# A change to a kernel

A Trainium2 kernel in raw Bass. Each change is traced through the code before it is run; then its result is given, and at the end why.

## The inputs

From the reference program:

~~~python
D_MODEL = 1024
BATCH = 1
SEQ = 256
DEPTH = 1
CHUNK = 64
GLA_HEADS = 4
GLA_DK = 64
GLA_DV = 128
GLA_GATE_RANK = 16
GLA_TAU = 16.0
ATT_HEADS = 8
ATT_DH = 64
IDX_HEADS = 8
IDX_DH = 32
TOPK_MAX = 256
Q_BLOCK = CHUNK
REL_BUCKETS = 32
REL_MAX_DIST = 128
N_GROUPS = 4
EXPERTS_PER_GROUP = 8
N_EXPERTS = N_GROUPS * EXPERTS_PER_GROUP
EXPERT_TOPK = 2
D_EXPERT = 128
EPS = 1e-6
GLA_QK_W = GLA_HEADS * GLA_DK
GLA_V_W = GLA_HEADS * GLA_DV
ATT_W = ATT_HEADS * ATT_DH
IDX_Q_W = IDX_HEADS * IDX_DH
SPLITS = (GLA_QK_W, GLA_QK_W, GLA_V_W, GLA_V_W, GLA_GATE_RANK, ATT_W, ATT_W, ATT_W, IDX_Q_W, IDX_DH, IDX_HEADS, D_MODEL, D_MODEL)
D_IN = 2 * GLA_QK_W + 2 * GLA_V_W + GLA_GATE_RANK + 3 * ATT_W + IDX_Q_W + IDX_DH + IDX_HEADS + 2 * D_MODEL
HEAD_DIM = 64
N_HEADS_FOX = 8
N_HEADS_DIL = 8
D_FOX = N_HEADS_FOX * HEAD_DIM
D_DIL = N_HEADS_DIL * HEAD_DIM
D_MIX = D_FOX + D_DIL
D_PROJ = 3 * D_FOX + 3 * D_DIL + N_HEADS_FOX
BLOCK = 128
ROPE_THETA = 10000.0
NEG = -1e30
def setup_inputs(seed=0):
    out = dict(first_inputs(seed))
    for name, value in second_inputs(seed + 1).items():
        if name != "x":
            out[name + "_2"] = value
    return out
def setup_inputs(seed=0):
    import zlib
    import numpy as np
    out = dict(_drawn_inputs(seed))
    spreads = {}
    factors = {'g_gla': 3.052,
     'g_q': 8.0,
     'g_k': 4.145,
     'b_re': 8.0,
     'q_norm_fox_2': 4.034,
     'q_norm_dil_2': 3.678,
     'k_norm_dil_2': 3.412,
     'out_norm_fox_2': 10.774,
     'out_norm_dil_2': 11.099,
     'b_router_group_2': 15.439,
     'b_router_expert_2': 27.009,
     'norm_ffn_2': 5.396}
    for name, (base, spread) in spreads.items():
        noise = np.random.default_rng([zlib.crc32(name.encode()), seed]).standard_normal(out[name].shape)
        drawn = base * np.exp(spread * noise) if base else spread * noise
        out[name] = jnp.asarray(drawn.astype(out[name].dtype))
    for name, factor in factors.items():
        out[name] = (out[name] * factor).astype(out[name].dtype)
    return out
~~~

## The kernel

This version passes the check below. Parts that the changes do not touch are left out, as marked.

~~~python
from contextlib import ExitStack
import numpy as np
import concourse.bass as bass
from concourse import mybir
F32 = mybir.dt.float32
I32 = mybir.dt.int32
ALU = mybir.AluOpType
ACT = mybir.ActivationFunctionType
AX = mybir.AxisListType
P = 128
T, D = 256, 1024
TT = T // P
# ... lines 13 to 20 left out
NE, NG, EPG = 32, 4, 8
NR_COLS = NG + NE
F1, F2 = 128, 512
EPS = 1e-6
NEG = -1e30
PICKED = -3e38
NEVER = 3e38
SLOTS = 32
NOWHERE = 4 * T
EG = 4
NGRP = NE // EG
RING = 6
SLOT = 4096
QA, KA, VA, RA, AL, QB, KB, VB, QI, KI, WI, GA, GB = (
    0, 256, 512, 1024, 1536, 1552, 2064, 2576, 3088, 3344, 3376, 3384, 4408)
R_MIX, R_FFN, R_MIX2, R_FFN2, R_OFOX, R_ODIL, R_GLA, R_GQ, R_GK, R_FQ, R_FK = (
    0, 8, 16, 24, 32, 36, 40, 41, 42, 43, 44)
NROWS = 45
C_ID, C_AFTER, C_BEFORE, C_ONES, C_UPTO, C_IOTA, C_CHUNK, C_COS, C_SIN, C_TOK, C_FOLD, C_ADM = (
# ... lines 40 to 45 left out
def shape_constants():
    c = np.zeros((P, NCONST1), np.float32)
    i, j = np.arange(P)[:, None], np.arange(P)[None, :]
    c[:, C_ID:C_ID + P] = i == j
    c[:, C_AFTER:C_AFTER + P] = (i > j) & (i // CHUNK == j // CHUNK)
# ... lines 51 to 57 stand in the diff
    inv = (1.0 / np.power(np.float32(10000.0), np.arange(0, DH, 2, dtype=np.float32) / np.float32(DH))).astype(np.float32)
    t, s = np.arange(T)[:, None], np.arange(T)[None, :]
    ang = np.arange(T, dtype=np.float32)[:, None] * inv[None, :]
# ... lines 61 to 82 left out
def program(nc, a, out):
    with ExitStack() as ctx:
# ... lines 85 to 90 left out
        x_sb = xx[:, 0:TT * D].rearrange("p (t d) -> p t d", t=TT)
        xnT = xx[:, TT * D:SLOT].rearrange("p (k t) -> p k t", k=KD)
# ... lines 93 to 96 left out
        b_route = sb("b_route", [P, 2, NR_COLS])
# ... lines 98 to 101 left out
        posm = sb("posm", [P, TT, NE + 2 * EG])
# ... lines 103 to 169 left out
        junk = [kb3(12, TT, D), xs]
        lg = [kb(at, TT * NR_COLS).rearrange("p (t n) -> p t n", t=TT) for at in (20, 16)]
        sel = [kb(at, TT * NE).rearrange("p (t n) -> p t n", t=TT) for at in (21, 16.5)]
        route_g = [kb(at, TT * 2 * 16).rearrange("p (t i n) -> p t i n", t=TT, i=2) for at in (22, 16.75)]
        route_e = [kb(at, TT * 2 * 40).rearrange("p (t i n) -> p t i n", t=TT, i=2) for at in (23, 17)]
        route_m = [kb(at, TT * 2 * 8).rearrange("p (t i n) -> p t i n", t=TT, i=2) for at in (24, 17.75)]
        route_t = [kb(at, TT * NG).rearrange("p (t n) -> p t n", t=TT) for at in (25, 17.875)]
        rows = kb(72, P)
        ps = ctx.enter_context(nc.psum_tensor("ps", [P, 8 * 512], F32))
        def bank(b, n=512, o=0):
            return ps[:, b * 512 + o:b * 512 + o + n]
# ... lines 181 to 198 left out
        s_dve = sem("dve_step")
# ... lines 200 to 208 left out
        s_sq = sem("norm_sums")
        s_ms = sem("means")
        s_rt = sem("roots")
        s_xs = sem("norm_scaled")
        s_rs = sem("norm_factors")
        s_ntp = sem("norm_transposed")
# ... lines 215 to 258 left out
        s_fo = sem("forget_product_out")
# ... lines 260 to 268 left out
        s_xn = sem("residual_added")
# ... lines 270 to 277 left out
        s_rl = sem("router_logits")
        s_rexp_in = sem("router_exp_in")
        s_rexp = sem("router_exp")
        s_sel = sem("routed")
        s_cnt = sem("expert_counts")
        s_pos = sem("route_positions")
# ... lines 284 to 309 left out
        ident = const[:, C_ID:C_ID + P]
        ones = const[:, C_ONES:C_ONES + P]
# ... lines 312 to 325 left out
        S_BLK2 = S_MOE1 - 7
        CH2_WO = 6
# ... lines 328 to 334 stand in the diff
        TURNS1, TURNS2 = 3 * NGRP // RING, 3 * NE // RING
        ORDER2 = [(j, kind) for j in range(EG) for kind in "gud"]
# ... lines 337 to 346 left out
        def _(sp):
            sp.dma_start(const[:, C_ID:C_ID + P], a["shape_const"][:, C_ID:C_ID + P]).then_inc(s_id, 16)
            for tt in range(TT):
                sp.dma_start(x_sb[:, tt, :], a["x"][0][tt * P:(tt + 1) * P, :]).then_inc((s_x, s_x1)[tt], 16)
# ... lines 351 to 391 left out
            first = [sp.alloc_register(f"sp_first{b}") for b in (0, 1)]
# ... lines 393 to 415 left out
            q1 = sp.snap(sp.snap(done) * TURNS1)
# ... lines 417 to 422 left out
            def load_moe2(n, g, s, q):
                j, kind = ORDER2[n]
                e = g * EG + j if isinstance(g, int) else sp.snap(g * EG + j)
# ... lines 426 to 432 stand in the diff
            for n in (2, 0, 1, 3, 4):
                load_moe2(n, 0, FIRST2[n], q1)
            sp.wait_ge(s_fsc, 8)
# ... lines 436 to 454 stand in the diff
                    for n in range(12):
                        load_moe2(n, g, LOOP2 + n, q)
# ... lines 457 to 461 left out
            sp.dma_start(out[:, 0:512].rearrange("(t p) d -> p t d", p=P), x_sb[:, :, 0:512]).then_inc(s_out, 16)
# ... lines 463 to 470 stand in the diff
        x_rstd = stat[:, 174:176]
        m8 = stat[:, 112:120]
        m16 = stat[:, 112:128].rearrange("p (t n) -> p t n", t=TT)
# ... lines 474 to 525 left out
        N_SMALL = 16 * len(SMALL)
        NTP0 = (0, 4, 12, 16)
# ... lines 528 to 533 stand in the diff
            elif m % 2 == 1:
                eng.wait_ge(s_xn, 2 * (m - 1) + 2 * tt + 2)
# ... lines 536 to 539 left out
        def _(pool):
# ... lines 541 to 550 left out
            for tt in range(TT):
                nk = P * (tt + 1)
                pool.wait_ge(s_mask, tt + 1)
                pool.tensor_tensor(bm[tt], bm[tt], pick_mask[:, tt:tt + 1, 0:nk].broadcast_to([P, AH, nk]),
                                   ALU.add).then_inc(s_bm, 1)
# ... lines 556 to 609 left out
        def _(act):
            act.dma_start(gcol[:, 0:KD], a["g_mix"][0].rearrange("(p k) -> p k", p=P)).then_inc(s_gain, 16)
            def root(n):
                act.wait_ge(s_ms, n)
                act.activation(st_r, st_a, ACT.Sqrt).then_inc(s_rt, 1)
            def warm_root(i):
                act.activation(warm[:, 1 + i:2 + i], warm[:, 0:1], ACT.Sqrt)
            def out_sums(i, tt, normalised):
                act.wait_ge(s_on, normalised)
                act.activation(junk_o[i][:, tt, :], o_tm[i][:, tt, :], ACT.Square,
                               accum_out=st_a[:, 2 * i + tt:2 * i + tt + 1]).then_inc(s_osq, 1)
# ... lines 621 to 625 left out
            def both_attentions():
                for i in range(8 + 1):
                    if i < 8:
                        tt, m = PAIRS[i]
                        nk = NKV[tt]
                        for e in range(2):
# ... lines 632 to 634 left out
                            act.activation(p, p, ACT.Exp, scale=-1.0, bias=negmax[:, c:c + 1],
                                           accum_out=rsum[:, c:c + 1]).then_inc(s_fex, 1)
# ... lines 637 to 643 left out
                    if i < 8:
                        for e in range(2):
# ... lines 646 to 648 left out
                            act.activation(p, p, ACT.Exp, scale=-1.0, bias=d_negmax[:, c:c + 1],
                                           accum_out=d_rsum[:, c:c + 1]).then_inc(s_dex, 1)
# ... lines 651 to 653 left out
            def norm(m, row):
# ... lines 655 to 659 left out
                def squares():
                    for tt in range(TT):
                        x_ready(act, m, tt)
                        act.activation((junk[0] if m == 0 else junk2)[:, tt, :], x_sb[:, tt, :], ACT.Square,
                                       accum_out=st_a[:, tt:tt + 1]).then_inc(s_sq, 1)
# ... lines 665 to 668 left out
                for k in (4, 5, 6, 7) if m == 0 else (0, 1, 4, 5):
                    act.wait_ge(s_ntp, NTP0[m] + k // 2 + 1)
                    act.activation((x_T if m == 0 else xnT)[:, k, :], bank(norm_bank(m) + k // 2, T, (k % 2) * T), ACT.Copy,
                                   scale=gcol[:, row + k:row + k + 1]).then_inc(s_nev_a, 1)
                if m > 0:
                    squares()
                    root(ROOTS[f"x{m}"])
# ... lines 676 to 690 stand in the diff
                if m == 1:
                    for tt in range(TT):
                        act.wait_ge(s_xs, 3 + tt)
                        act.dma_start(xs_dram[tt * P:(tt + 1) * P, :], xs[:, tt, :]).then_inc(s_xd, 16)
            def sparse_attention():
                for i in range(8 + 1):
                    if i < 8:
                        tt, m = PAIRS[i]
                        nk = NKV[tt]
                        for e in range(2):
# ... lines 701 to 703 left out
                            act.activation(p, p, ACT.Exp, scale=-1.0, bias=negmax[:, c:c + 1],
                                           accum_out=rsum[:, c:c + 1]).then_inc(s_ex, 1)
                    if i >= 1:
# ... lines 707 to 710 left out
                        act.activation(two(probT, nw), two(bank(2 * (i % 2)), nw), ACT.Copy).then_inc(s_pT, 1)
            def moe(b):
# ... lines 713 to 726 left out
                def group2(n):
                    for j in range(EG):
                        u1 = act.snap(n * EG + (j + 1))
                        gate(u1, j)
                        if j == 0:
                            act.wait_ge(s_ptp[1], act.snap(n + 1))
                            act.wait_ge(s_scat, act.snap(n * EG + 2))
                            act.activation(pick_T2[:, 0:2 * T], bank(4), ACT.Copy).then_inc(s_pkT[1], 1)
# ... lines 735 to 795 left out
            for n in range(3):
# ... lines 797 to 799 left out
                if n == 0:
                    act.wait_ge(s_go, 1)
                    for i in range(2):
                        act.activation(og.rearrange("p t (n i e) -> p t n i e", n=2, i=2)[:, :, :, i],
                                       bank(6 + i).rearrange("p (t n e) -> p t n e", t=TT, n=2),
                                       ACT.Copy).then_inc(s_gog, 1)
                    root(ROOTS["gla"])
                if n == 1:
                    act.wait_ge(s_gtp, 1)
                    act.activation(gla_T, tiles4(4), ACT.Copy, scale=gcol[:, R_GLA:R_GLA + 1]).then_inc(s_gT, 1)
            act.wait_ge(s_mask, 2)
            act.wait_ge(s_htp, 1)
            act.activation(qT, tiles4(4), ACT.Copy, scale=gcol[:, R_GQ:R_GQ + 1]).then_inc(s_hT_a, 1)
            sparse_attention()
            act.wait_ge(s_otp, 1)
            act.activation(att_T, tiles4(4), ACT.Copy).then_inc(s_oT, 1)
# ... lines 816 to 819 left out
            act.activation(lg[0], lg[0], ACT.Exp).then_inc(s_rexp, 1)
            moe(0)
# ... lines 822 to 828 stand in the diff
                if n == 0:
                    act.wait_ge(s_fz, 2)
# ... lines 831 to 835 left out
                if n == 1:
                    act.wait_ge(s_fc, 1)
                    act.wait_ge(s_clr, 64)
                    for p0, e in ((96, 0), (32, 1)):
                        act.activation(aug_l2[p0:p0 + AH, e],
                                       bank(4, T)[p0:p0 + AH].unsqueeze(1).broadcast_to([AH, AH // 2, T]),
                                       ACT.Copy).then_inc(s_aug, 1)
# ... lines 843 to 870 left out
        def _(dve):
            done = [0]
            def step(ins):
                done[0] += 1
                ins.then_inc(s_dve, 1)
                dve.wait_ge(s_dve, done[0])
            def note(ins):
                done[0] += 1
                ins.then_inc(s_dve, 1)
            def rstd(name, n, width):
                dve.tensor_scalar(st_a, st_a, 4.0 / width, 4 * EPS, ALU.mult, ALU.add).then_inc(s_ms, 1)
                dve.wait_ge(s_rt, ROOTS[name])
                dve.wait_ge(s_ms, ROOTS[name])
                step(dve.reciprocal(st_y, st_r))
                step(dve.tensor_tensor(st_z, st_a, st_y, ALU.mult))
                step(dve.scalar_tensor_tensor(out=st_z, in0=st_z, scalar=-1.0, in1=st_y, op0=ALU.mult, op1=ALU.mult))
                step(dve.scalar_tensor_tensor(out=st_y, in0=st_z, scalar=3.0, in1=st_y, op0=ALU.add, op1=ALU.mult))
            def norm(m, row):
                if m == 0:
# ... lines 890 to 894 left out
                    dve.wait_ge(s_sq, 2)
# ... lines 896 to 900 left out
                    dve.tensor_copy(x_rstd, st_y[:, 0:TT]).then_inc(s_diag, 1)
# ... lines 902 to 904 left out
                    for k in (0, 4):
                        dve.tensor_tensor(xnT[:, k:k + 4, :], x_T[:, k:k + 4, :],
                                          bank(5, T).unsqueeze(1).broadcast_to([P, 4, T]), ALU.mult).then_inc(s_xs, 1)
# ... lines 908 to 911 left out
                for k in (2, 3, 6, 7):
                    dve.wait_ge(s_ntp, NTP0[m] + k // 2 + 1)
                    dve.tensor_scalar(xnT[:, k, :], bank(norm_bank(m) + k // 2, T, (k % 2) * T), gcol[:, row + k:row + k + 1], None,
                                      ALU.mult).then_inc(s_nev_d, 1)
                if m > 0:
# ... lines 917 to 935 stand in the diff
                rstd(name, g, n)
                xv = x.rearrange("p (g n) -> p g n", n=n)
                return dve.tensor_tensor(xv, xv, st_y[:, 0:g].unsqueeze(2).broadcast_to([P, g, n]), ALU.mult)
            def sparse_attention(beside):
                for i in range(8):
# ... lines 941 to 945 left out
                    for e in range(2):
                        c = 8 * tt + 2 * m + e
                        dve.tensor_tensor_reduce(out=prob[i % 2][:, e * T:e * T + nk], in0=bank(4 + e, nk),
                                                 in1=bm[tt][:, 2 * m + e, :], scale=-1.0, scalar=NEVER, op0=ALU.add,
                                                 op1=ALU.min, accum_out=negmax[:, c:c + 1]).then_inc(s_lg, 1)
# ... lines 951 to 979 left out
            def both_attentions():
                for i in range(8):
# ... lines 982 to 986 left out
                    for e in range(2):
                        c = 8 * tt + 2 * m + e
                        dve.tensor_tensor_reduce(out=f_prob[i % 2][:, e * T:e * T + nk], in0=bank(4, nk, e * T),
                                                 in1=const2[:, C2_CAUSAL + tt * T:C2_CAUSAL + tt * T + nk], scale=-1.0,
                                                 scalar=NEVER, op0=ALU.add, op1=ALU.min,
                                                 accum_out=negmax[:, c:c + 1]).then_inc(s_flg, 1)
# ... lines 993 to 997 left out
                    for e in range(2):
                        c = 8 * tt + 2 * m + e
                        dve.tensor_tensor_reduce(out=d_prob[i % 2][:, e * T:e * T + nk], in0=bank(5 + e, nk),
                                                 in1=const2[:, C2_DILMASK + tt * T:C2_DILMASK + tt * T + nk],
                                                 scale=-1.0, scalar=NEVER, op0=ALU.add, op1=ALU.min,
                                                 accum_out=d_negmax[:, c:c + 1]).then_inc(s_dlg, 1)
# ... lines 1004 to 1011 left out
            def pick_slots(b, c0, i=0):
                shape = [P, TT, EG, SLOTS]
                iota = const[:, C_IOTA:C_IOTA + SLOTS].unsqueeze(1).unsqueeze(1).broadcast_to(shape)
                dve.tensor_tensor((pick2 if b == 1 else picks[i]).rearrange("p t (j s) -> p t j s", j=EG),
                                  posm[:, :, group_columns(c0)].unsqueeze(3).broadcast_to(shape), iota,
                                  ALU.is_equal).then_inc(s_pick[b], 1)
# ... lines 1018 to 1034 left out
            def clear_route(b):
# ... lines 1036 to 1038 left out
                    dve.sem_inc(s_ysb_d[b], 1)
                note(dve.memset(route_g[b][:, :, :, :], NEG))
# ... lines 1041 to 1085 stand in the diff
                step(dve.tensor_reduce(st_a[:, TT:2 * TT], comb[:, :, 0:NE], AX.X, ALU.add))
                step(dve.tensor_tensor(st_a[:, 0:TT], st_a[:, 0:TT], st_a[:, TT:2 * TT], ALU.mult))
                step(dve.reciprocal(st_a[:, 0:TT], st_a[:, 0:TT]))
                step(dve.tensor_tensor(comb[:, :, 0:NE], comb[:, :, 0:NE],
                                       st_a[:, 0:TT].unsqueeze(2).broadcast_to([P, TT, NE]), ALU.mult))
                step(dve.tensor_copy(comb[:, :, NE:], comb[:, :, 0:EG]))
# ... lines 1092 to 1097 stand in the diff
                dve.tensor_copy(nround[0:1, b:b + 1], st_a[0:1, 5:6]).then_inc(s_rounds, 1)
                if b == 0:
                    pick_slots(0, EG, 1)
            def moe(b):
# ... lines 1102 to 1107 left out
                def gathered(n):
                    for half in range(2):
                        dve.wait_ge(s_xgp[b], n * 2 + half + 1 if isinstance(n, int) else dve.snap(n * 2 + (half + 1)))
# ... lines 1111 to 1132 left out
                def group2(n, r, c_next):
                    gathered(n)
                    for j in range(EG):
                        u1 = dve.snap(n * EG + (j + 1))
                        hidden(u1, j)
                        dve.wait_ge(s_h[1], u1)
                        dve.transpose(hid[1][:, j, :].rearrange("p (c s) -> p c s", c=4),
                                      hid_tm[1][:, j % 2].rearrange("p (u c) -> p c u", c=4)).then_inc(s_hid[1], 1)
                        if j == 0:
                            dve.wait_ge(s_ptp[1], dve.snap(n + 1))
                            dve.wait_ge(s_scat, dve.snap(n * EG + 2))
                            dve.tensor_copy(pick_T2[:, 2 * T:4 * T], bank(5)).then_inc(s_pkT_d, 1)
                            next_picks(n, r, c_next)
                        dve.wait_ge(s_y[1], u1)
                        dve.wait_ge(s_scat, u1)
                        dve.tensor_copy(y_exp[:, j % 2], bank(4 + j % 2, T)).then_inc(s_ysb_d[1], 1)
# ... lines 1149 to 1288 left out
            for n in range(4):
# ... lines 1290 to 1295 left out
                dve.tensor_tensor(mixT[:, 2 * n:2 * n + 2, :], mixT[:, 2 * n:2 * n + 2, :], gb,
                                  ALU.add).then_inc(s_mix, 1)
            clear_route(0)
            for n, (half, tt) in enumerate(OUT_ORDER):
                xv = x_sb[:, tt, half * 512:half * 512 + 512]
                dve.wait_ge(s_wo, n + 1)
# ... lines 1302 to 1309 stand in the diff
            dve.wait_ge(s_f, 2)
            for tt in range(TT):
                dve.scalar_tensor_tensor(out=f_z[:, tt * AH:(tt + 1) * AH], in0=bank(5, AH, tt * AH),
                                         scalar=x_rstd[:, tt:tt + 1], in1=b_fa[:, :], op0=ALU.mult,
                                         op1=ALU.add).then_inc(s_fz, 1)
            for n, dst in enumerate((q2_tm, k2_tm, q_tm, k_tm, v_tm)):
# ... lines 1316 to 1322 left out
                if n == 1:
# ... lines 1324 to 1331 left out
                    group_norm("dil", arena[:, 20 * 256:28 * 256], kb(12, 2048), 32, DH).then_inc(s_dn, 1)
# ... lines 1333 to 1347 left out
            def add_product(n, i, tt, half, done):
                xv = x_sb[:, tt, half * 512:half * 512 + 512]
                dve.wait_ge(s_wo, 4 + n)
                dve.scalar_tensor_tensor(out=xv, in0=bank(BRANCH_BANK[(i, tt)][half]),
                                         scalar=st_y[:, 2 * i + tt:2 * i + tt + 1], in1=xv, op0=ALU.mult,
                                         op1=ALU.add).then_inc(done, 1)
# ... lines 1354 to 1360 left out
            dve.wait_ge(s_fo, 2)
            add_product(3, DIL, 0, 0, s_xn)
            add_product(4, DIL, 0, 1, s_xn)
            dve.wait_ge(s_osq, 4)
            rstd("out1", 4, AW)
# ... lines 1366 to 1378 stand in the diff
        def _(pe):
            read = [0]
            def mm(dst, w, x, start, stop):
                ins = pe.matmul(dst, w, x, start=start, stop=stop, skip_group_check=True)
                if read[0]:
                    ins.then_inc(s_used, read[0])
                    read[0] = 0
                    return None
                return ins
# ... lines 1388 to 1396 left out
            def transposes(m_count, src, b0, sem_done, every):
                for m in range(m_count):
                    for tt in range(TT):
                        ins = pe.transpose(bank(b0 + m // 2, P, (m % 2) * T + tt * P), src(m, tt), ident)
                        if read[0]:
                            ins.then_inc(s_used, read[0])
# ... lines 1403 to 1405 left out
            def norm(m):
                if m == 0:
                    pe.wait_ge(s_id, 16)
                    for tt in range(TT):
                        x_ready(pe, 0, tt)
                        for k in range(KD):
                            ins = pe.transpose(bank(norm_bank(0) + k // 2, P, (k % 2) * T + tt * P),
                                               x_sb[:, tt, :].rearrange("p (i k) -> p k i", k=KD)[:, k, :], ident)
                            if tt == 1 and k % 2 == 1:
                                ins.then_inc(s_ntp, 1)
                    return
                for tt in range(TT):
                    x_ready(pe, m, tt)
                    for k in range(KD):
                        ins = pe.transpose(bank(norm_bank(m) + k // 2, P, (k % 2) * T + tt * P),
                                           x_sb[:, tt, :].rearrange("p (i k) -> p k i", k=KD)[:, k, :], ident)
                        if tt == 1 and k % 2 == 1:
                            ins.then_inc(s_ntp, 1)
# ... lines 1424 to 1430 stand in the diff
                        read[0] = 0
                    if k % 2 == 1:
                        ins.then_inc(s_ntp, 1)
            def normed_tile(m, tt, k):
                pe.wait_ge((s_nev_a, s_nev_d)[k // 2 % 2], NEV0[m] + 4 * tt + 2 * (k // 4) + k % 2 + 1)
            def router(b, tt):
                for k in range(KD):
                    normed_tile(2 * b + 1, tt, k)
                    if k == 0:
# ... lines 1440 to 1447 stand in the diff
                for tt in range(TT):
# ... lines 1449 to 1569 left out
            def out_product(w0, q, src):
                for n, (half, tt) in enumerate(OUT_ORDER):
                    if n < 2:
                        arrived(w0 + half, q)
                    w = slot3(w0 + half, KD, 512)
# ... lines 1575 to 1607 stand in the diff
                rounds = pe.alloc_register(f"pe_rounds{b}")
                done = pe.alloc_register(f"pe_done{b}")
                pe.reg_mov(rounds, 1)
                pe.reg_mov(done, 0)
# ... lines 1612 to 1714 left out
                def group2(n, c, q):
# ... lines 1716 to 1722 left out
                    for j in range(EG):
# ... lines 1724 to 1738 left out
                        if j == 0:
                            pe.wait_ge(s_pick[1], val(n * 2 + 2))
                            pe.wait_ge(s_rounds, 2)
                            for e in range(EG):
                                for tt in range(TT):
                                    ins = pe.transpose(bank(4 + e // 2, P, (e % 2) * T + tt * P),
                                                       pick_w4[:, tt, e * P:(e + 1) * P], ident)
                                    if read[0]:
                                        ins.then_inc(s_used, read[0])
# ... lines 1748 to 1756 left out
                        for f in range(F2 // P):
                            for part in range(4):
                                ins = mm(bank(4 + j % 2, T)[32 * part:32 * part + 32],
                                         hid[1][:, j, f * SLOTS:(f + 1) * SLOTS], w[:, f, part * T:(part + 1) * T], f == 0,
                                         f == F2 // P - 1)
                        ins.then_inc(s_y[1], 1)
# ... lines 1763 to 1769 stand in the diff
                    group(1, FIRST1[3:6], 0, 1)
                    for n in range(2, 6):
                        group(n, AHEAD1[n], 0, n % 2, n // 4)
# ... lines 1773 to 1778 stand in the diff
                        if b == 0:
                            q = pe.snap(r * TURNS1 + g)
# ... lines 1781 to 1975 left out
            q1 = moe(0, 0)
# ... lines 1977 to 2042 left out
            branch_transposes(DIL, 1)
# ... lines 2044 to 2058 stand in the diff
         "w_out", "g_ffn", "w_rg", "b_rg", "w_re", "b_re", "w_gate", "w_up", "w_down", "norm_mix_2", "w_in_2",
         "b_forget_2", "q_norm_fox_2", "k_norm_fox_2", "q_norm_dil_2", "k_norm_dil_2", "out_norm_fox_2",
# ... lines 2061 to 2074 left out
~~~

## The check

Each version is built for the chip and then run in the instruction-level simulator with its race detector on. The run must end, and the outputs must be finite and agree with the reference within bounds. A version can fail by a data race, a semaphore race, a deadlock, NaN or inf, wrong values, a read of memory that it has not written, or a refusal by the build. The simulator fills memory that was never written with NaN and refuses most reads of bytes that still belong to an earlier tile.

## Change 1, to the kernel above

~~~diff
--- before.py
+++ after.py
@@ -51,7 +51,7 @@
     c[:, C_BEFORE:C_BEFORE + P] = i < j
     c[:, C_ONES:C_ONES + P] = 1.0
     c[:, C_UPTO:C_UPTO + P] = i <= j
-    c[:, C_IOTA:C_IOTA + SLOTS] = np.arange(SLOTS)
+    c[:, C_IOTA:C_IOTA + SLOTS] = 1 + np.arange(SLOTS)
     c[:, C_FOLD:C_FOLD + AH] = i % 32 == np.arange(AH)[None, :]
     c[:, C_CHUNK:C_CHUNK + 2] = i // CHUNK == np.arange(2)[None, :]
     c[:, C_TOK:C_TOK + TT] = i + P * np.arange(TT)[None, :] - NOWHERE
@@ -328,7 +328,9 @@
         ORDER_IN2 = (3, 4, 0, 1, 2, 5)
         S_MOE2 = S_BLK2 + 8
         FIRST1 = [S_MOE1, S_MOE1 + 1, S_MOE1 + 2, -3, -1, -2]
-        FIRST2 = [S_MOE2, S_MOE2 + 1, -5, S_MOE2 + 2, S_MOE2 + 3, -2, S_MOE2 + 4, -1, S_MOE2 + 5, S_MOE2 + 6, -3, -4]
+        FIRST2 = [S_MOE2, S_MOE2 + 1, -5, S_MOE2 + 2, S_MOE2 + 3, -2] + [S_MOE2 + 4 + n for n in range(6)]
+        SECOND2 = [S_MOE2 + 10, S_MOE2 + 11, -1, S_MOE2 + 12, S_MOE2 + 13, -3, S_MOE2 + 14, S_MOE2 + 15, -4,
+                   S_MOE2 + 16, S_MOE2 + 17, S_MOE2 + 18]
         AHEAD1 = {2: [S_MOE1 + 3 + n for n in range(3)], 3: [-5, S_MOE1 + 6, S_MOE1 + 7], 4: [-3, -1, -2],
                   5: [S_MOE1 + 8 + n for n in range(3)]}
         LOOP1, LOOP2 = S_MOE1 - 7, S_MOE2 - 5
@@ -426,7 +428,7 @@
                 w = a[{"g": "w_gate_2", "u": "w_up_2", "d": "w_down_2"}[kind]][0][bass.ds(e, 1)]
                 dst = slot3(s, F2 // P, D) if kind == "d" else slot3(s, KD, F2)
                 w = w.rearrange("o (p k) f -> (o p) k f", p=P)
-                if isinstance(g, int) and n == 9:
+                if isinstance(g, int) and (g, n) == (0, 9):
                     load(s, q, whole(dst[:, KD // 2:], w[:, KD // 2:]))
                 else:
                     load(s, q, whole(dst, w))
@@ -436,19 +438,23 @@
             load_moe2(5, 0, FIRST2[5], q1)
             sp.wait_ge(s_flg, 16)
             sp.wait_ge(s_dlg, 16)
-            load_moe2(7, 0, FIRST2[7], q1)
+            load_moe2(2, 1, SECOND2[2], q1)
             sp.wait_ge(s_dpv, 8)
-            load_moe2(10, 0, FIRST2[10], q1)
+            load_moe2(5, 1, SECOND2[5], q1)
             w_half = a["w_gate_2"][0][EG - 1].rearrange("(p k) f -> p k f", p=P)[:, 0:KD // 2]
             sp.dma_start(half_w, w_half).then_inc(s_half, 16)
-            for n in (6, 8):
+            for n in (6, 7):
                 load_moe2(n, 0, FIRST2[n], q1)
             sp.wait_ge(s_pos, 2)
             sp.wait_ge(s_xs, 6)
-            for n in (11, 9):
+            load_moe2(8, 1, SECOND2[8], q1)
+            for n in range(8, 12):
                 load_moe2(n, 0, FIRST2[n], q1)
+            for n in range(12):
+                if SECOND2[n] >= 0:
+                    load_moe2(n, 1, SECOND2[n], q1)
             sp.reg_mov(rounds[1], 1)
-            sp.reg_mov(first[1], 1)
+            sp.reg_mov(first[1], 2)
             with sp.Fori(0, rounds[1]) as r:
                 with sp.Fori(first[1], NGRP) as g:
                     q = sp.snap(q1 + r * TURNS2 + g * 2)
@@ -463,8 +469,9 @@
             sp.wait_ge(s_fin_d, 4)
             sp.dma_start(out_quarter(3), x_quarter(3)).then_inc(s_out, 16)
             sp.wait_ge(s_out, 48)
-        ROOTS = {"x0": 1, "dsa": 2, "gla": 3, "x1": 4, "x2": 5, "dil": 6, "fox": 7, "out0": 8, "out1": 9,
-                 "x3": 10}
+        ROOTS = {"x0": 1, "dsa": 2, "gla": 3, ("x1", 0): 4, ("x1", 1): 5, "x2": 6, "dil": 7, "fox": 8, "out0": 9,
+                 "out1": 10, ("x3", 0): 11, ("x3", 1): 12}
+        FACTORS = {("x1", 0): 1, ("x1", 1): 2, "x2": 3, ("x3", 0): 4, ("x3", 1): 5}
         st_a, st_r, st_y, st_z = stat[:, 0:32], stat[:, 32:64], stat[:, 64:96], stat[:, 224:256]
         w_idx = stat[:, 96:112]
         warm = stat[:, 168:174]
@@ -528,6 +535,14 @@
         NEV0 = (0, 4, 12, 16)
         def norm_bank(m):
             return 4
+        def tile_place(m, tt, k):
+            if (m, tt) == (3, 0):
+                return bank((0, 2)[k // 2 % 2], P, (2 * (k // 4) + k % 2) * P)
+            return bank(norm_bank(m) + k // 2, P, (k % 2) * T + tt * P)
+        def tile_written(m, tt, k):
+            return NTP0[m] + 4 * tt + (3 + k // 2 % 2 if (m, tt) == (3, 0) else k // 2 + 1)
+        def tile_stat(v, tt):
+            return v[:, 16 + tt:17 + tt]
         def x_ready(eng, m, tt):
             if m == 0:
                 eng.wait_ge((s_x, s_x1)[tt], 16)
@@ -676,15 +691,17 @@
             def norm_by_tile(m, row):
                 for tt in range(TT):
                     x_ready(act, m, tt)
-                    act.activation(junk[m // 2][:, tt, :], x_sb[:, tt, :], ACT.Square, accum_out=st_a[:, tt:tt + 1]).then_inc(s_sq, 1)
+                    act.activation(junk[m // 2][:, tt, :], x_sb[:, tt, :], ACT.Square,
+                                   accum_out=tile_stat(st_a, tt)).then_inc(s_sq, 1)
                     for k in (0, 1, 4, 5):
-                        act.wait_ge(s_ntp, NTP0[m] + 4 * tt + k // 2 + 1)
-                        act.activation(xnT[:, k, tt * P:(tt + 1) * P],
-                                       bank(norm_bank(m) + k // 2, P, (k % 2) * T + tt * P), ACT.Copy,
+                        act.wait_ge(s_ntp, tile_written(m, tt, k))
+                        act.activation(xnT[:, k, tt * P:(tt + 1) * P], tile_place(m, tt, k), ACT.Copy,
                                        scale=gcol[:, row + k:row + k + 1]).then_inc(s_nev_a, 1)
-                root(ROOTS[f"x{m}"])
-                act.wait_ge(s_rs, m)
+                        if k == 1:
+                            act.wait_ge(s_ms, ROOTS[f"x{m}", tt])
+                            act.activation(tile_stat(st_r, tt), tile_stat(st_a, tt), ACT.Sqrt).then_inc(s_rt, 1)
                 for tt in range(TT):
+                    act.wait_ge(s_rs, FACTORS[f"x{m}", tt])
                     act.activation(xs[:, tt, :].rearrange("p (k i) -> p i k", k=KD),
                                    x_sb[:, tt, :].rearrange("p (i k) -> p i k", k=KD), ACT.Copy,
                                    scale=x_rstd[:, tt:tt + 1]).then_inc(s_xs, 1)
@@ -822,7 +839,7 @@
             norm(2, R_MIX2)
             act.wait_ge(s_f, 1)
             act.activation(f_parts, bank(2, T), ACT.Copy).then_inc(s_fpe, 1)
-            act.wait_ge(s_rs, 2)
+            act.wait_ge(s_rs, FACTORS["x2"])
             for n, dst in enumerate((q2_tm, k2_tm, q_tm, k_tm, v_tm)):
                 act.wait_ge(s_proj, CH_BG + n + 1)
                 act.activation(dst[:, 0, :], bank(2 * (n % 2)), ACT.Copy, scale=x_rstd[:, 0:1]).then_inc(s_pev_a, 1)
@@ -917,19 +934,27 @@
                     dve.wait_ge(s_sq, 2 * m + 2)
                     rstd(f"x{m}", TT, D)
                     dve.tensor_copy(x_rstd, st_y[:, 0:TT]).then_inc(s_rs, 1)
-                    dve.wait_ge(s_rs, m)
+                    dve.wait_ge(s_rs, FACTORS[f"x{m}"])
             def norm_tile(m, row, tt):
                 dve.wait_ge(s_xn, 2 * (m - 1) + 2 * tt + 2)
                 for k in (2, 3, 6, 7):
-                    dve.wait_ge(s_ntp, NTP0[m] + 4 * tt + k // 2 + 1)
-                    dve.tensor_scalar(xnT[:, k, tt * P:(tt + 1) * P],
-                                      bank(norm_bank(m) + k // 2, P, (k % 2) * T + tt * P),
+                    if k == 6:
+                        a = tile_stat(st_a, tt)
+                        dve.wait_ge(s_sq, 2 * m + tt + 1)
+                        dve.tensor_scalar(a, a, 4.0 / D, 4 * EPS, ALU.mult, ALU.add).then_inc(s_ms, 1)
+                    dve.wait_ge(s_ntp, tile_written(m, tt, k))
+                    dve.tensor_scalar(xnT[:, k, tt * P:(tt + 1) * P], tile_place(m, tt, k),
                                       gcol[:, row + k:row + k + 1], None, ALU.mult).then_inc(s_nev_d, 1)
-            def norm_factors(m):
-                dve.wait_ge(s_sq, 2 * m + 2)
-                rstd(f"x{m}", TT, D)
-                dve.tensor_copy(x_rstd, st_y[:, 0:TT]).then_inc(s_rs, 1)
-                dve.wait_ge(s_rs, m)
+            def norm_factors(m, tt):
+                a, r, y, z = [tile_stat(v, tt) for v in (st_a, st_r, st_y, st_z)]
+                dve.wait_ge(s_rt, ROOTS[f"x{m}", tt])
+                dve.wait_ge(s_ms, ROOTS[f"x{m}", tt])
+                step(dve.reciprocal(y, r))
+                step(dve.tensor_tensor(z, a, y, ALU.mult))
+                step(dve.scalar_tensor_tensor(out=z, in0=z, scalar=-1.0, in1=y, op0=ALU.mult, op1=ALU.mult))
+                dve.scalar_tensor_tensor(out=x_rstd[:, tt:tt + 1], in0=z, scalar=3.0, in1=y, op0=ALU.add,
+                                         op1=ALU.mult).then_inc(s_rs, 1)
+                dve.wait_ge(s_rs, FACTORS[f"x{m}", tt])
             def group_norm(name, x, sq, g, n):
                 step(dve.tensor_tensor(sq, x, x, ALU.mult))
                 step(dve.tensor_reduce(st_a[:, 0:g], sq.rearrange("p (g n) -> p g n", n=n), AX.X, ALU.add))
@@ -1041,45 +1066,41 @@
                 note(dve.memset(route_e[b][:, :, :, :], NEVER))
                 step(dve.memset(route_m[b][:, :, :, :], NEVER))
                 step(dve.memset(route_g[b][:, :, 0, 8:15], NEVER))
+            def route_tile(b, tt):
+                gl, gr, el, er = [v[:, tt, i, :] for v in (route_g[b], route_e[b]) for i in range(2)]
+                mg, me = route_m[b][:, tt, 0, :], route_m[b][:, tt, 1, :]
+                m_tile, g_off = m16[:, tt, :], route_t[b][:, tt, 0:NG]
+                dve.wait_ge(s_rl, 2 * b + tt + 1)
+                step(dve.scalar_tensor_tensor(out=lg[b][:, tt, :], in0=bank(4, NR_COLS, tt * NR_COLS),
+                                              scalar=x_rstd[:, tt:tt + 1], in1=b_route[:, b, :], op0=ALU.mult,
+                                              op1=ALU.add))
+                step(dve.tensor_copy(gl[:, 0:NG], lg[b][:, tt, 0:NG]))
+                step(dve.max(m_tile, gl[:, 0:8]))
+                step(dve.tensor_copy(mg[:, 0:1], m_tile[:, 0:1]))
+                step(dve.match_replace(gr, mg, gl, PICKED))
+                step(dve.tensor_scalar(g_off, gr[:, 0:NG], PICKED, NEG, ALU.not_equal, ALU.mult))
+                step(dve.tensor_tensor(el[:, 0:NE].rearrange("p (g e) -> p g e", g=NG),
+                                       lg[b][:, tt, NG:].rearrange("p (g e) -> p g e", g=NG),
+                                       g_off.unsqueeze(2).broadcast_to([P, NG, EPG]), ALU.add))
+                step(dve.max(m_tile, el[:, 0:NE]))
+                step(dve.tensor_copy(me[:, 0:2], m_tile[:, 0:2]))
+                step(dve.match_replace(er, me, el, PICKED))
+                dve.tensor_scalar(sel[b][:, tt, :], er[:, 0:NE], PICKED, None, ALU.is_equal).then_inc(s_sel, 1)
             def route(b):
-                gl, gr, el, er = route_g[b][:, :, 0, :], route_g[b][:, :, 1, :], route_e[b][:, :, 0, :], route_e[b][:, :, 1, :]
+                el = route_e[b][:, :, 0, :]
                 mg, me = route_m[b][:, :, 0, :], route_m[b][:, :, 1, :]
-                dve.wait_ge(s_rl, b + 1)
-                for tt in range(TT):
-                    step(dve.scalar_tensor_tensor(out=lg[b][:, tt, :], in0=bank(4, NR_COLS, tt * NR_COLS),
-                                                  scalar=x_rstd[:, tt:tt + 1], in1=b_route[:, b, :], op0=ALU.mult,
-                                                  op1=ALU.add))
-                step(dve.tensor_copy(gl[:, :, 0:NG], lg[b][:, :, 0:NG]))
-                note(dve.max(m16[:, 0, :], gl[:, 0, 0:8]))
-                step(dve.max(m16[:, 1, :], gl[:, 1, 0:8]))
-                step(dve.tensor_copy(mg[:, :, 0:1], m16[:, :, 0:1]))
-                note(dve.match_replace(gr[:, 0, :], mg[:, 0, :], gl[:, 0, :], PICKED))
-                step(dve.match_replace(gr[:, 1, :], mg[:, 1, :], gl[:, 1, :], PICKED))
-                g_off = route_t[b][:, :, 0:NG]
-                step(dve.tensor_scalar(g_off, gr[:, :, 0:NG], PICKED, -NEG, ALU.is_equal, ALU.mult))
-                step(dve.tensor_scalar(g_off, g_off, NEG, None, ALU.add))
-                step(dve.tensor_tensor(el[:, :, 0:NE].rearrange("p t (g e) -> p t g e", g=NG),
-                                       lg[b][:, :, NG:].rearrange("p t (g e) -> p t g e", g=NG),
-                                       g_off.unsqueeze(3).broadcast_to([P, TT, NG, EPG]), ALU.add))
-                note(dve.max(m16[:, 0, :], el[:, 0, 0:NE]))
-                step(dve.max(m16[:, 1, :], el[:, 1, 0:NE]))
-                step(dve.tensor_copy(me[:, :, 0:2], m16[:, :, 0:2]))
-                note(dve.match_replace(er[:, 0, :], me[:, 0, :], el[:, 0, :], PICKED))
-                step(dve.match_replace(er[:, 1, :], me[:, 1, :], el[:, 1, :], PICKED))
-                dve.tensor_scalar(sel[b], er[:, :, 0:NE], PICKED, None, ALU.is_equal).then_inc(s_sel, 1)
                 step(dve.tensor_tensor(lg[b][:, :, 0:NG], lg[b][:, :, 0:NG], mg[:, :, 0:1].broadcast_to([P, TT, NG]),
                                        ALU.subtract))
                 dve.tensor_tensor(lg[b][:, :, NG:], el[:, :, 0:NE], me[:, :, 0:1].broadcast_to([P, TT, NE]),
                                   ALU.subtract).then_inc(s_rexp_in, 1)
-                dve.wait_ge(s_sel, b + 1)
+                dve.wait_ge(s_sel, 2 * b + 2)
                 dve.wait_ge(s_pos, b + 1)
                 step(dve.scalar_tensor_tensor(out=posm[:, :, 0:NE],
                                               in0=bank(5, TT * NE).rearrange("p (t n) -> p t n", t=TT), scalar=1.0,
                                               in1=sel[b], op0=ALU.add, op1=ALU.mult))
-                step(dve.tensor_scalar(posm[:, :, 0:NE], posm[:, :, 0:NE], -1.0, None, ALU.add))
+                pick_slots(b, 0)
                 step(dve.tensor_scalar(posm[:, :, NE:], posm[:, :, 0:2 * EG], -float(SLOTS), None, ALU.add))
                 dve.sem_inc(s_posm[b], 1)
-                pick_slots(b, 0)
                 dve.wait_ge(s_rexp, b + 1)
                 step(dve.tensor_reduce(st_a[:, 0:TT], lg[b][:, :, 0:NG], AX.X, ALU.add))
                 step(dve.tensor_tensor(comb[:, :, 0:NE], lg[b][:, :, NG:], sel[b], ALU.mult))
@@ -1092,6 +1113,7 @@
                 dve.wait_ge(s_cnt, b + 1)
                 weigh_slots(b, 0, 1)
                 step(dve.tensor_reduce(st_a[0:1, 4:5], bank(4, NE)[0:1], AX.X, ALU.max))
+                step(dve.tensor_scalar(st_a[0:1, 4:5], st_a[0:1, 4:5], float(SLOTS), None, ALU.add))
                 step(dve.tensor_scalar(st_a[0:1, 8:16], const[0:1, C_IOTA:C_IOTA + T // SLOTS], float(SLOTS),
                                        st_a[0:1, 4:5], ALU.mult, ALU.is_lt))
                 step(dve.tensor_reduce(st_a[0:1, 5:6], st_a[0:1, 8:16], AX.X, ALU.add))
@@ -1302,8 +1324,11 @@
                 dve.tensor_tensor(xv, bank(2 * tt + half), xv, ALU.add).then_inc(s_xn, 1)
                 if n == 2:
                     norm_tile(1, R_FFN, 0)
+                    norm_factors(1, 0)
+                    route_tile(0, 0)
             norm_tile(1, R_FFN, 1)
-            norm_factors(1)
+            norm_factors(1, 1)
+            route_tile(0, 1)
             route(0)
             moe(0)
             norm(2, R_MIX2)
@@ -1366,13 +1391,16 @@
             dve.sem_inc(s_orf, 1)
             clear_route(1)
             add_product(5, FOX, 1, 0, s_fo)
+            norm_tile(3, R_FFN2, 0)
+            norm_factors(3, 0)
             add_product(6, FOX, 1, 1, s_fo)
             dve.wait_ge(s_fo, 4)
             add_product(7, DIL, 1, 0, s_xn)
-            norm_tile(3, R_FFN2, 0)
+            route_tile(1, 0)
             add_product(8, DIL, 1, 1, s_xn)
             norm_tile(3, R_FFN2, 1)
-            norm_factors(3)
+            norm_factors(3, 1)
+            route_tile(1, 1)
             route(1)
             moe(1)
         @block.tensor
@@ -1424,7 +1452,7 @@
             def norm_tile(m, tt):
                 x_ready(pe, m, tt)
                 for k in range(KD):
-                    ins = pe.transpose(bank(norm_bank(m) + k // 2, P, (k % 2) * T + tt * P),
+                    ins = pe.transpose(tile_place(m, tt, k),
                                        x_sb[:, tt, :].rearrange("p (i k) -> p k i", k=KD)[:, k, :], ident)
                     if read[0]:
                         ins.then_inc(s_used, read[0])
@@ -1440,8 +1468,10 @@
                         normed_tile(2 * b + 1, tt, 1)
                     ins = mm(bank(4, NR_COLS, tt * NR_COLS), xnT[:, k, tt * P:(tt + 1) * P], w_route[b][:, k, :],
                              k == 0, k == KD - 1)
-                if tt == 1:
-                    ins.then_inc(s_rl, 1)
+                ins.then_inc(s_rl, 1)
+            def open_accumulator(b, half, tt):
+                pe.wait_ge(s_xn, 4 * b + 2 * tt + half + 1)
+                mm(bank(2 * tt + half), ident, x_sb[:, tt, half * 512:half * 512 + 512], True, False)
             def normed(m, k):
                 pe.wait_ge((s_nev_a, s_nev_d)[k // 2 % 2], NEV0[m] + 2 * (k // 4) + k % 2 + 1)
             def tm_chunk(w, b0, between=None):
@@ -1575,33 +1605,33 @@
                     for k in range(KD):
                         if n == 0 and k % 2 == 0:
                             pe.wait_ge(s_mix, 4 + k // 2 + 1)
+                        if (n, k) == (3, 2):
+                            router(0, 0)
                         ins = mm(bank(2 * tt + half), src[:, k, tt * P:(tt + 1) * P], w[:, k, :], k == 0,
                                  k == KD - 1)
                     ins.then_inc(s_wo, 1)
                     read[0] += n >= 2
                     if n == 2:
                         norm_tile(1, 0)
-                router(0, 0)
+                open_accumulator(0, 0, 0)
                 norm_tile(1, 1)
             def moe(b, q_base):
-                def open_accumulator(half, tt):
-                    pe.wait_ge(s_xn, 4 * b + 2 * tt + half + 1)
-                    mm(bank(2 * tt + half), ident, x_sb[:, tt, half * 512:half * 512 + 512], True, False)
                 router(b, 1)
                 if b == 0:
-                    open_accumulator(0, 0)
-                    open_accumulator(1, 0)
-                    open_accumulator(0, 1)
-                    open_accumulator(1, 1)
+                    open_accumulator(0, 1, 0)
+                    open_accumulator(0, 0, 1)
+                    open_accumulator(0, 1, 1)
                 else:
                     for part in range(4):
                         mm(bank(part), ident, x_sb[:, :, part * T:(part + 1) * T], True, False)
-                pe.wait_ge(s_sel, b + 1)
                 before = const[:, C_BEFORE:C_BEFORE + P]
                 pe.wait_ge(s_nev_a, NEV0[2 * b + 1] + 8)
                 pe.wait_ge(s_nev_d, NEV0[2 * b + 1] + 8)
-                mm(bank(5, 2 * NE), before, sel[b][:, :, :], True, False)
-                mm(bank(5, NE, NE), ones, sel[b][:, 0, :], False, True).then_inc(s_pos, 1)
+                pe.wait_ge(s_sel, 2 * b + 1)
+                mm(bank(5, NE), before, sel[b][:, 0, :], True, True)
+                mm(bank(5, NE, NE), ones, sel[b][:, 0, :], True, False)
+                pe.wait_ge(s_sel, 2 * b + 2)
+                mm(bank(5, NE, NE), before, sel[b][:, 1, :], False, True).then_inc(s_pos, 1)
                 mm(bank(4, NE), ones, sel[b][:, 0, :], True, False)
                 mm(bank(4, NE), ones, sel[b][:, 1, :], False, True).then_inc(s_cnt, 1)
                 pe.wait_ge(s_xs, 2 * b + 4)
@@ -1763,7 +1793,7 @@
                         read[0] += c[3 * j + 2] >= 0
                 s0 = (LOOP1, LOOP2)[b]
                 first = pe.alloc_register(f"pe_first{b}")
-                pe.reg_mov(first, 3 if b == 0 else 1)
+                pe.reg_mov(first, 3 if b == 0 else 2)
                 if b == 0:
                     gather(0)
                     group(0, FIRST1[0:3], 0, 0)
@@ -1773,6 +1803,7 @@
                     pe.wait_ge(s_xg[0], 2 * 6 + 2)
                 else:
                     group2(0, FIRST2, q_base)
+                    group2(1, SECOND2, q_base)
                 release()
                 with pe.Fori(0, rounds) as r:
                     with pe.Fori(first, NGRP // 2 if b == 0 else NGRP) as g:
@@ -2044,15 +2075,14 @@
             branch_product(DIL, 0, 1, w_dil)
             pe.wait_ge(s_fo, 2)
             branch_product(FOX, 1, 0, w_fox)
+            norm_tile(3, 0)
             branch_product(FOX, 1, 1, w_fox)
             read[0] += 1
             branch_product(DIL, 1, 0, w_dil)
-            pe.wait_ge(s_fo, 4)
-            norm_tile(3, 0)
+            router(1, 0)
             branch_product(DIL, 1, 1, w_dil)
-            router(1, 0)
+            read[0] += 1
             norm_tile(3, 1)
-            read[0] += 1
             moe(1, q1)
 CONSTS = ("shape_const", "shape_const2", "shape_onehot", "shape_heads")
 NAMES = ("x", "g_mix", "w_in", "w_alpha2", "b_alpha", "g_gla", "w_br_gla", "g_q", "g_k", "rel_bias", "w_br_att",
~~~

### Trace

1. Hunks in order.
 - Constants: `C_IOTA` becomes 1..32.
 - Slots: `FIRST2` is rewritten, `SECOND2` is new.
 - SP: the half-load condition is `(0, 9)`; group 1 is loaded statically; `first[1]` is 2.
 - `ROOTS` and `FACTORS` get per-tile keys.
 - `tile_place`, `tile_written` and `tile_stat` are new: banks 0 and 2 for (3,0), stat column 16+tt.
 - ACT `norm_by_tile`: square, root and factor per tile (`s_sq`, `s_ms`, `s_rt`, `s_rs`); the x2 wait is renumbered.
 - DVE: `norm_tile`, `norm_factors(m, tt)`, and `route_tile`, split out of `route`. `posm` keeps its +1; the round count is shifted; call order changes in both blocks.
 - PE: `s_rl` per tile, `router(0,0)` inside product 3, one accumulator opened early, positions in three matmuls on bank 5, two static `group2` calls, the tail reordered, the `s_fo` 4 wait removed.

2. Iota. `posm = (pos + 1) * sel` is 0 for an unselected token and pos+1 otherwise. Slots compare with 1..32, so position 0 hits slot 0 and 0 hits nothing. Subtracting 32 for the next round gives pos 32 the value 1, and unselected tokens -32. The rounds test was 32·i < max; now it is 32·(i+1) < max+32, with its own `step`. Same count. Any other `C_IOTA` reader is left out.

3. `pick_slots(b, 0)` moves ahead of the `posm[:, :, NE:]` update. For `c0` 0 it needs experts 0..3, written by the stepped instruction before it. The body of `group_columns` is left out, but the original columns hold those experts.

4. Ring arithmetic. `FIRST2` takes S+0..S+9 (ten) plus -5 and -2. `SECOND2` takes S+10..S+18 (nine) plus -1, -3, -4. The next ring index is S+19. The loop at g=2 uses LOOP2+n with q raised by 4 turns of 6: S-5+24+n = S+19+n, a match. At g=7 it continues by 12 per group. The fixed slots -1, -3, -4 keep their old waits (`s_flg`/`s_dlg`, `s_dpv`, `s_pos`/`s_xs`), and each is still filled once.

5. Can the SP loads deadlock? n=6,7 fill S+4 and S+5, the slots that n=6,8 filled before. n=8 fills S+6, which needs S+0 released by group 0's first gate; that gate needs only S+0, already loaded. `load_moe2(8, 1, ...)` waits on nothing in group 0. No cycle.

6. Does PE take the half-weight for group 1 as well? The PE code that picks `half_w` lies in the lines left out (1716 to 1738). SP now loads n=9 of g=1 whole, into S+16. Whether PE tests n==0 or merely a Python int cannot be read. This stays a risk, not a finding.

7. Counts. `s_ms`/`s_rt`: x0 1, dsa 2, gla 3, x1 4 and 5, x2 6, dil 7, fox 8, out0 9, out1 10, x3 11 and 12. `s_sq` for m=1 is 3 and 4, for m=3 is 7 and 8, equal to `2*m+tt+1`. `s_rs`: 1, 2, 3, 4, 5. `s_rl`: 1, 2, 3, 4. `s_sel`: the same, with waits at `2*b+1` and `2*b+2`.

8. Does the ACT/DVE exchange cycle? ACT does the square, then k=0,1, then waits `s_ms`. DVE does k=2,3, waits `s_sq`, increments `s_ms`, then does 6,7, and only then waits `s_rt`. The square precedes ACT's wait and the `s_ms` increment precedes DVE's. No cycle.

9. Same-engine reads on DVE. The Trainium skill's Vector page says the DRAIN does not make a read-after-write safe. `norm_factors` waits on `s_ms` before using `a`, each link is stepped, and the write of `x_rstd` is followed by a wait on `s_rs`. `route_tile` steps every link; `sel` is awaited with `s_sel` before `posm`.

10. Statistics columns. `add_product(6..8)` read `st_y` columns 0..3 after `norm_factors(3, 0)`; that writes columns 80, 240 and 174 of `stat`, all outside 64..67. `route` uses `st_a` 0..15, not 16 or 17. The full-width `rstd("out1")` reads column 16 too. The printed `s_orf` increment follows it, but the ACT wait, if any, is left out. The old square into column 0 had the same exposure.

11. Bank 4 in block 1. PE writes router tile 0 at columns 0..35 after its k=0,1 evacuations. DVE then reads it in `route_tile(0, 0)`. Can `norm_tile(1, 1)` write bank 4 during that read? It waits for `s_xn` 4, which DVE's n=3 add posts after the stepped read. Closed. The Trainium skill's PSUM page makes any same-bank, same-quadrant overlap an error, so this order matters. `route_tile(0, 1)` reads bank 4 while PE works on bank 5; the counts matmul on bank 4 waits for `s_sel` 2b+2.

12. Bank 5. Matmul 1 finishes columns 0..31. Matmul 2 starts columns 32..63, clearing bits but not data. Matmul 3 adds `before`·sel1 there. Tile 1 gets sel0's totals plus its own prefix, as before. Both nev waits of +8 precede them.

13. Accumulator 0 opens after `s_xn` 1, when bank 0 has been evacuated; nothing printed touches bank 0 until the experts. Router(0,0) inside product 3 uses bank 4 against bank 3, and `read[0]` is already 0 at k=2, so its last `ins` is not None.

14. Tile (3,0). Bank 0 takes k=0,1,4,5 at columns 0,128,256,384; bank 2 takes k=2,3,6,7. Bank 0 is complete at `s_ntp` 16+3, bank 2 at 16+4; `tile_written` gives exactly 3 and 4, so no engine reads a bank PE is still filling. `moe(1)` writes banks 0..3 after `router(1, 1)`, which waits for later evacuations.

15. Removed wait `s_fo` 4. Do the FOX and DIL tile-1 products avoid banks 0, 2 and 4 at the wrong times? `BRANCH_BANK` is left out. The old order wrote banks 4..7 after DIL(1,0) with no wait for its add, so DIL(1,0) lies in 0..3, and the old wait suggests FOX tile 1 lies in 4..7. `router(1, 0)` writes bank 4 from k=0 on after only ACT's first tile-0 evacuations, which wait for neither `add_product(5)` nor 6. Safe if FOX tile 1 is not in bank 4 and DIL tile 1 is in 1 and 3. Nothing printed contradicts it.

16. Order in block 2. PE: FOX10, norm, FOX11, DIL10, router, DIL11, norm. DVE: add 5, norm, factors, add 6, add 7, route, add 8. Each DVE wait on PE is met by an earlier PE item, and `x_ready(3, 0)` needs `s_xn` 6, posted by adds 3 and 4. `norm_tile(3, 1)` needs 8, after every add. The moved `read[0]` lands on a k=0 transpose, which has no `s_ntp` increment.

17. `g_off`: `not_equal` times NEG gives zero for the picked group and -1e30 for others, equal to the two old steps. The padding of `mg` and `gl` is unchanged per tile.

18. Weighing. No printed line fails. The riskiest new access is the (3,0) transposes into banks 0 and 2, with `router(1, 0)` on bank 4. `tile_written` closes the reads; the branch banks stay unseen. The forecast is a pass, with leftover risk of a race there or wrong values from the half-weight test.

Verdict before the run: it passes the check (chance of passing: 71 in 100).

### Result

The version passed the check. It also gave the right result on a Trainium2 chip.

## Why change 1 passed

A near version failed with a data race:

~~~text
PsumBankConflict: PSUM bank conflict (core 0): DVE READ(ps) and the earlier PE WRITE(ps) both use PSUM bank 4, partitions 0-31, and nothing orders them: the earlier instruction is PE instruction #573 and engine DVE is only synchronized with PE instructions through #567.
Prior Instruction I-2705 :  PE Matmult out=[dt.float32@ps_set+2048:[[4096, 128], [1, 32]]] in=[dt.float32@arena_set+5376:[[23040, 128], [1, 32]], dt.float32@const_set+384:[[812, 128], [1, 128]]] start_tensor_calc=True stop_tensor_calc=False tile_size=(128, 128) tile_position=(0, 0) 
[cut]
~~~

From that version to this one (the hunks that bear on the fault; 10 others are left out):

~~~diff
--- before.py
+++ after.py
@@ -1615,15 +1623,15 @@
                     open_accumulator(0, 1, 1)
                 else:
-                    open_quarters(0, (1, 3))
-                    open_quarters(1, range(4))
+                    for part in range(4):
+                        mm(bank(part), ident, x_sb[:, :, part * T:(part + 1) * T], True, False)
                 before = const[:, C_BEFORE:C_BEFORE + P]
                 pe.wait_ge(s_nev_a, NEV0[2 * b + 1] + 8)
                 pe.wait_ge(s_nev_d, NEV0[2 * b + 1] + 8)
                 pe.wait_ge(s_sel, 2 * b + 1)
+                mm(bank(5, NE), before, sel[b][:, 0, :], True, True)
                 mm(bank(5, NE, NE), ones, sel[b][:, 0, :], True, False)
-                mm(bank(5, NE), before, sel[b][:, 0, :], True, True)
-                mm(bank(4, NE), ones, sel[b][:, 0, :], True, False)
                 pe.wait_ge(s_sel, 2 * b + 2)
                 mm(bank(5, NE, NE), before, sel[b][:, 1, :], False, True).then_inc(s_pos, 1)
+                mm(bank(4, NE), ones, sel[b][:, 0, :], True, False)
                 mm(bank(4, NE), ones, sel[b][:, 1, :], False, True).then_inc(s_cnt, 1)
                 pe.wait_ge(s_xs, 2 * b + 4)
~~~

Splitting the router by tile creates the tightest spot. PE may start the position sums after tile 0's `s_sel`, while DVE's `route_tile(b, 1)` still has to read its logits with `in0=bank(4, NR_COLS, tt * NR_COLS)`. The count sum also writes bank 4. In this version both count matmuls follow `pe.wait_ge(s_sel, 2 * b + 2)`. The last instruction of `route_tile(b, 1)` posts that value, after its stepped read of bank 4. Between the two `s_sel` waits, PE touches only bank 5.

The near version issued `mm(bank(4, NE), ones, sel[b][:, 0, :], True, False)` after only `s_sel` 2b+1. The message's PE matmul matches: `ps_set+2048` is 4·512, 32 columns, `const_set+384` is the all-ones block, start True and stop False. Its other input, `arena_set+5376`, is 21·256, which fits `sel[0]` (placed at 21) and not `sel[1]` (at 16.5), so b is 0. The message does not print the DVE read, but `route_tile(0, 1)`'s logits read fits: DVE is synchronized through #567, and three accumulator matmuls and the two bank 5 matmuls after `router(0, 1)`'s last matmul make the count matmul #573. The two use different columns (0..31 against 36..71), but the Trainium skill's PSUM page makes any same-bank, same-quadrant overlap of two engines an error, and the message applies the same rule. The kernel before the change was protected by one `pe.wait_ge(s_sel, b + 1)` ahead of all these matmuls, posted after both tiles.

The trace in hindsight. The forecast was right. Step 11 decided it: "the counts matmul on bank 4 waits for `s_sel` 2b+2" is the ordering whose absence the near version's message reports. Step 14 correctly closed a separate risk, PE refilling banks 0 and 2 during evacuation; the near version's message does not name those banks.

Step 6 rested on left-out PE code for the half weight, step 15 on an inferred `BRANCH_BANK`, and step 10 left open an ACT wait on `s_orf`. The pass, with the right result on the chip, shows no wrong values or reported conflict from any of them, though the lines themselves remain unseen.

To carry over. When a semaphore posted once for two tiles is split into one post per tile, check each consumer moved under the earlier count for a write into a PSUM bank that the other tile's evacuation still reads, even at different columns.
